# Layer-1 output projection: reordering of the row-4 contributions of the first two column tiles, with the bank waits, start flags and `out_open` increments of `out_part` adjusted

A Trainium2 kernel in raw Bass, reviewed for correctness before it was run.

## The reference

~~~python
import math
import jax, jax.numpy as jnp
from jax import lax
import numpy as np
D_MODEL = 1024
BATCH = 1
SEQ = 512
DEPTH = 2
MEM_LEN = 256
N_MIXERS = 2
X_HEADS = 4
X_HEAD_DIM = 64
X_WIDTH = X_HEADS * X_HEAD_DIM
MIX_WIDTH = D_MODEL - X_WIDTH
M_HEADS = 4
M_HEAD_DIM = MIX_WIDTH // M_HEADS
M_CHUNK = 64
CONV_W = 4
D_HEADS = 6
D_HEAD_DIM = MIX_WIDTH // (2 * D_HEADS)
Q_BLOCK = 128
ROPE_THETA = 10000.0
FFN_HIDDEN = ((-(-8 * D_MODEL // 3)) + 255) // 256 * 256
A_IN = 4 * MIX_WIDTH + 2 * M_HEADS + X_WIDTH
B_IN = 3 * MIX_WIDTH + X_WIDTH
N_A = (DEPTH + 1) // 2
N_B = DEPTH // 2
kernel_name = "hybrid_mlstm_diffattn_memxattn"
def rmsnorm(x, g, eps=1e-6):
    xf = x.astype(jnp.float32)
    y = xf * lax.rsqrt(jnp.mean(xf * xf, axis=-1, keepdims=True) + eps)
    return (y * g.astype(jnp.float32)).astype(x.dtype)
def rope(x, pos):
    d = x.shape[-1]
    half = d // 2
    inv = jnp.power(ROPE_THETA, -jnp.arange(half, dtype=jnp.float32) * 2.0 / d)
    ang = pos.astype(jnp.float32)[..., None] * inv
    cos = jnp.cos(ang)[:, :, None, :]
    sin = jnp.sin(ang)[:, :, None, :]
    xf = x.astype(jnp.float32)
    x1, x2 = xf[..., :half], xf[..., half:]
    return jnp.concatenate([x1 * cos - x2 * sin, x2 * cos + x1 * sin], axis=-1).astype(x.dtype)
def causal_depthwise_conv(x, w, b):
    C = x.shape[-1]
    y = lax.conv_general_dilated(x, w[:, None, :].astype(x.dtype), window_strides=(1,),
                                 padding=[(CONV_W - 1, 0)],
                                 dimension_numbers=('NWC', 'WIO', 'NWC'),
                                 feature_group_count=C)
    return y + b.astype(x.dtype)
def mlstm_chunkwise(q, k, v, i_pre, f_pre):
    B, S, H, d = q.shape
    L = M_CHUNK
    NC = S // L
    to_chunks = lambda t: t.astype(jnp.float32).reshape(B, NC, L, H, d).transpose(1, 0, 3, 2, 4)
    qc, kc, vc = to_chunks(q), to_chunks(k), to_chunks(v)
    ic = i_pre.astype(jnp.float32).reshape(B, NC, L, H).transpose(1, 0, 3, 2)
    log_f = jax.nn.log_sigmoid(f_pre.astype(jnp.float32)).reshape(B, NC, L, H).transpose(1, 0, 3, 2)
    bc = jnp.cumsum(log_f, axis=-1)
    causal = jnp.tril(jnp.ones((L, L), dtype=bool))
    def step(carry, inp):
        C, n, m = carry
        qj, kj, vj, ij, bj = inp
        Dm = bj[..., :, None] - bj[..., None, :] + ij[..., None, :]
        Dm = jnp.where(causal, Dm, -jnp.inf)
        inter = bj + m[..., None]
        m_row = jnp.maximum(inter, jnp.max(Dm, axis=-1))
        Wt = jnp.exp(Dm - m_row[..., None])
        sc = jnp.exp(inter - m_row)
        Sw = jnp.einsum('bhld,bhsd->bhls', qj, kj) * Wt
        num = sc[..., None] * jnp.einsum('bhld,bhde->bhle', qj, C) + jnp.einsum('bhls,bhse->bhle', Sw, vj)
        den = sc * jnp.einsum('bhld,bhd->bhl', qj, n) + jnp.sum(Sw, axis=-1)
        h = num / jnp.maximum(jnp.abs(den), jnp.exp(-m_row))[..., None]
        m_new = m_row[..., -1]
        g = bj[..., -1:] - bj + ij
        wk = jnp.exp(g - m_new[..., None])
        decay = jnp.exp(bj[..., -1] + m - m_new)
        C_new = decay[..., None, None] * C + jnp.einsum('bhs,bhsd,bhse->bhde', wk, kj, vj)
        n_new = decay[..., None] * n + jnp.einsum('bhs,bhsd->bhd', wk, kj)
        return (C_new, n_new, m_new), h
    init = (jnp.zeros((B, H, d, d), jnp.float32), jnp.zeros((B, H, d), jnp.float32),
            jnp.zeros((B, H), jnp.float32))
    _, hs = lax.scan(step, init, (qc, kc, vc, ic, bc))
    return hs.transpose(1, 0, 3, 2, 4).reshape(B, S, H, d)
def mlstm_mixer(h, w_in, conv_w, conv_b, gate_b, head_norm):
    B, S, _ = h.shape
    p = h @ w_in
    qk_raw = p[..., :2 * MIX_WIDTH]
    v = p[..., 2 * MIX_WIDTH:3 * MIX_WIDTH]
    o = p[..., 3 * MIX_WIDTH:4 * MIX_WIDTH]
    gates = p[..., 4 * MIX_WIDTH:4 * MIX_WIDTH + 2 * M_HEADS] + gate_b.astype(p.dtype)
    xq = p[..., 4 * MIX_WIDTH + 2 * M_HEADS:]
    qk = jax.nn.silu(causal_depthwise_conv(qk_raw, conv_w, conv_b))
    q = qk[..., :MIX_WIDTH].reshape(B, S, M_HEADS, M_HEAD_DIM)
    k = qk[..., MIX_WIDTH:].reshape(B, S, M_HEADS, M_HEAD_DIM) * (M_HEAD_DIM ** -0.5)
    v = v.reshape(B, S, M_HEADS, M_HEAD_DIM)
    i_pre, f_pre = gates[..., :M_HEADS], gates[..., M_HEADS:]
    hs = mlstm_chunkwise(q, k, v, i_pre, f_pre)
    hs = rmsnorm(hs, head_norm).reshape(B, S, MIX_WIDTH).astype(h.dtype)
    return hs * jax.nn.sigmoid(o), xq
def diff_attention(h, positions, w_in, q_norm, k_norm, lam_vecs, subln, lambda_init):
    B, S, _ = h.shape
    p = h @ w_in
    q = p[..., :MIX_WIDTH].reshape(B, S, 2 * D_HEADS, D_HEAD_DIM)
    k = p[..., MIX_WIDTH:2 * MIX_WIDTH].reshape(B, S, 2 * D_HEADS, D_HEAD_DIM)
    v = p[..., 2 * MIX_WIDTH:3 * MIX_WIDTH].reshape(B, S, D_HEADS, 2 * D_HEAD_DIM)
    xq = p[..., 3 * MIX_WIDTH:]
    q = rope(rmsnorm(q, q_norm), positions)
    k = rope(rmsnorm(k, k_norm), positions)
    lv = lam_vecs.astype(jnp.float32)
    lam = jnp.exp(jnp.sum(lv[0] * lv[1])) - jnp.exp(jnp.sum(lv[2] * lv[3])) + lambda_init
    qh = q.transpose(0, 2, 1, 3)
    kh = k.transpose(0, 2, 1, 3)
    vh = v.transpose(0, 2, 1, 3)
    NB = S // Q_BLOCK
    qb = qh.reshape(B, 2 * D_HEADS, NB, Q_BLOCK, D_HEAD_DIM).transpose(2, 0, 1, 3, 4)
    key_idx = jnp.arange(S)
    scale = D_HEAD_DIM ** -0.5
    def block(args):
        qblk, bi = args
        s = jnp.einsum('bhqd,bhkd->bhqk', qblk, kh).astype(jnp.float32) * scale
        q_idx = bi * Q_BLOCK + jnp.arange(Q_BLOCK)
        s = jnp.where(key_idx[None, :] <= q_idx[:, None], s, -jnp.inf)
        pr = jax.nn.softmax(s, axis=-1).reshape(B, D_HEADS, 2, Q_BLOCK, S)
        a = (pr[:, :, 0] - lam * pr[:, :, 1]).astype(vh.dtype)
        return jnp.einsum('bhqk,bhke->bhqe', a, vh)
    o = lax.map(block, (qb, jnp.arange(NB)))
    o = o.transpose(1, 0, 3, 2, 4).reshape(B, S, D_HEADS, 2 * D_HEAD_DIM)
    o = rmsnorm(o, subln) * (1.0 - lambda_init)
    return o.reshape(B, S, MIX_WIDTH), xq
def memory_cross_attention(xq, mem, mem_norm, w_mem_kv, q_norm, k_norm):
    B, S, _ = xq.shape
    q = rmsnorm(xq.reshape(B, S, X_HEADS, X_HEAD_DIM), q_norm)
    kv = rmsnorm(mem, mem_norm) @ w_mem_kv
    M = kv.shape[1]
    k = rmsnorm(kv[..., :X_WIDTH].reshape(B, M, X_HEADS, X_HEAD_DIM), k_norm)
    v = kv[..., X_WIDTH:].reshape(B, M, X_HEADS, X_HEAD_DIM)
    s = jnp.einsum('bshd,bmhd->bhsm', q, k).astype(jnp.float32) * (X_HEAD_DIM ** -0.5)
    pr = jax.nn.softmax(s, axis=-1).astype(v.dtype)
    return jnp.einsum('bhsm,bmhd->bshd', pr, v).reshape(B, S, X_WIDTH)
def setup_inputs(seed: int = 0) -> dict:
    key = jax.random.key(seed)
    ks = jax.random.split(key, 32)
    f32 = jnp.float32
    nrm = lambda k, shape, s: jax.random.normal(k, shape, f32) * s
    gain = lambda k, shape: 1.0 + 0.02 * jax.random.normal(k, shape, f32)
    x = jax.random.normal(ks[0], (BATCH, SEQ, D_MODEL), f32)
    mem = jax.random.normal(ks[1], (BATCH, MEM_LEN, D_MODEL), f32)
    offset = jax.random.randint(ks[2], (BATCH, 1), 0, 1024, dtype=jnp.int32)
    positions = offset + jnp.arange(SEQ, dtype=jnp.int32)[None, :]
    i_bias = 0.1 * jax.random.normal(ks[22], (N_A, M_HEADS), f32)
    f_bias = jnp.linspace(3.0, 6.0, M_HEADS, dtype=f32)[None, :] + 0.1 * jax.random.normal(ks[23], (N_A, M_HEADS), f32)
    return {
        "x": x,
        "mem": mem,
        "positions": positions,
        "norm1": gain(ks[3], (DEPTH, D_MODEL)),
        "w_out": nrm(ks[4], (DEPTH, D_MODEL, D_MODEL), D_MODEL ** -0.5),
        "xq_norm": gain(ks[5], (DEPTH, X_HEAD_DIM)),
        "xk_norm": gain(ks[6], (DEPTH, X_HEAD_DIM)),
        "mem_norm": gain(ks[7], (DEPTH, D_MODEL)),
        "w_mem_kv": nrm(ks[8], (DEPTH, D_MODEL, 2 * X_WIDTH), D_MODEL ** -0.5),
        "norm2": gain(ks[9], (DEPTH, D_MODEL)),
        "w_gate_up": nrm(ks[10], (DEPTH, D_MODEL, 2 * FFN_HIDDEN), D_MODEL ** -0.5),
        "w_down": nrm(ks[11], (DEPTH, FFN_HIDDEN, D_MODEL), FFN_HIDDEN ** -0.5),
        "a_w_in": nrm(ks[12], (N_A, D_MODEL, A_IN), D_MODEL ** -0.5),
        "a_conv_w": nrm(ks[13], (N_A, CONV_W, 2 * MIX_WIDTH), CONV_W ** -0.5),
        "a_conv_b": nrm(ks[14], (N_A, 2 * MIX_WIDTH), 0.02),
        "a_gate_b": jnp.concatenate([i_bias, f_bias], axis=-1),
        "a_head_norm": gain(ks[15], (N_A, M_HEADS, M_HEAD_DIM)),
        "b_w_in": nrm(ks[16], (N_B, D_MODEL, B_IN), D_MODEL ** -0.5),
        "b_q_norm": gain(ks[17], (N_B, D_HEAD_DIM)),
        "b_k_norm": gain(ks[18], (N_B, D_HEAD_DIM)),
        "b_lambda": nrm(ks[19], (N_B, 4, D_HEAD_DIM), 0.1),
        "b_subln": gain(ks[20], (N_B, 2 * D_HEAD_DIM)),
    }
def reference(x, mem, positions, norm1, w_out, xq_norm, xk_norm, mem_norm, w_mem_kv, norm2,
              w_gate_up, w_down, a_w_in, a_conv_w, a_conv_b, a_gate_b, a_head_norm,
              b_w_in, b_q_norm, b_k_norm, b_lambda, b_subln):
    for i in range(DEPTH):
        j = i // N_MIXERS
        h = rmsnorm(x, norm1[i])
        if i % N_MIXERS == 0:
            mix, xq = mlstm_mixer(h, a_w_in[j], a_conv_w[j], a_conv_b[j], a_gate_b[j], a_head_norm[j])
        else:
            lambda_init = 0.8 - 0.6 * math.exp(-0.3 * i)
            mix, xq = diff_attention(h, positions, b_w_in[j], b_q_norm[j], b_k_norm[j],
                                     b_lambda[j], b_subln[j], lambda_init)
        xo = memory_cross_attention(xq, mem, mem_norm[i], w_mem_kv[i], xq_norm[i], xk_norm[i])
        x = x + jnp.concatenate([mix, xo], axis=-1) @ w_out[i]
        h = rmsnorm(x, norm2[i])
        gu = h @ w_gate_up[i]
        x = x + (jax.nn.silu(gu[..., :FFN_HIDDEN]) * gu[..., FFN_HIDDEN:]) @ w_down[i]
    return x
_drawn_inputs = setup_inputs
def setup_inputs(seed=0):
    import zlib
    import numpy as np
    out = dict(_drawn_inputs(seed))
    spreads = {}
    factors = {'xq_norm': 8.0,
     'xk_norm': 8.0,
     'mem_norm': 8.0,
     'norm2': 2.951,
     'a_conv_b': 7.073,
     'a_head_norm': 4.744,
     'b_q_norm': 8.0,
     'b_k_norm': 8.0,
     'b_subln': 6.802}
    for name, (base, spread) in spreads.items():
        noise = np.random.default_rng([zlib.crc32(name.encode()), seed]).standard_normal(out[name].shape)
        drawn = base * np.exp(spread * noise) if base else spread * noise
        out[name] = __import__('jax').numpy.asarray(drawn.astype(out[name].dtype))
    for name, factor in factors.items():
        out[name] = (out[name] * factor).astype(out[name].dtype)
    return out
~~~

## The kernel before

This version gave wrong values:

~~~text
output 0 (1, 512, 1024): relative error 6.870e-02 (under 2e-2 is asked for); farthest at (0, 20, 110): 11.681028366088867 for 19.142818450927734
~~~

Parts that the change does not touch are left out, as marked.

~~~python
import math
from contextlib import ExitStack
import concourse.bass as bass
import numpy as np
from concourse import mybir
F32 = mybir.dt.float32
F32R = mybir.dt.float32r
I32 = mybir.dt.int32
ALU = mybir.AluOpType
ACT = mybir.ActivationFunctionType
AX = mybir.AxisListType
P = 128
D = 1024
SEQ = 512
MEM = 256
KD = D // P
NT = SEQ // P
MT_TILES = MEM // P
MIX = 768
XW = 256
XH_DIM = 64
MH = 4
MHD = MIX // MH
VW = MHD + 1
CONV = 4
QKC = 2 * MIX // P
MC = MIX // P
FFN = 2816
HC = FFN // P
A_IN = 4 * MIX + 2 * MH + XW
B_IN = 3 * MIX + XW
GATE_COL = 4 * MIX
XQ_COL_A = 4 * MIX + 2 * MH
LAMBDA_INIT = 0.8 - 0.6 * math.exp(-0.3 * 1)
EPS = 1e-6
RAW = 4
SPLIT = 3
R_N1, R_N2, R_MN, R_CW, R_CB, R_HN, R_SL, R_XQ, R_XK, R_BQ, R_BK = 0, 16, 32, 48, 96, 108, 114, 115, 117, 119, 120
N_PRM = 121
C_ID, C_BD, C_ROT, C_NEG, C_BIG, C_SEL, C_GSEL, C_INV = 0, 128, 256, 384, 512, 640, 640 + MH * P, 640 + MH * P + 8
N_CON = C_INV + 1
# ... lines 42 to 60 left out
PROJ = (("q", 0), ("q", 1), ("v", 0), ("v", 1), ("m", 0), ("q", 2), ("m", 1), ("q", 3), ("m", 2), ("q", 4), ("m", 3),
        ("v", 2), ("q", 5), ("m", 4), ("q", 6), ("m", 5), ("v", 3), ("q", 7), ("m", 6), ("q", 8), ("m", 7), ("v", 4),
        ("q", 9), ("q", 10), ("q", 11), ("v", 5))
T_XA = len(PROJ)
T_O = T_XA + 2
T_OUT = [T_O + MC, 0]
SEG = [(0, 8), (8, 8), (16, 6)]
N_FFN = 2 * HC + KD * len(SEG)
T_FFN = [T_OUT[0] + KD, 0]
T_B = T_FFN[0] + N_FFN
T_XB = T_B + 2
T_OUT[1] = T_B + 3 * MC + 2
T_FFN[1] = T_OUT[1] + KD
N_TILES = T_FFN[1] + N_FFN
T_Z = N_TILES
OUT_ROWS = [[0, 1, 2, 3, 4, 5, 6, 7], [0, 1, 2, 3, 4, 6, 7]]
OPEN = 5
# ... lines 78 to 93 left out
def tile_k(n):
    for layer in range(2):
        for s, (_, nh) in enumerate(SEG):
            down = seg_base(layer, s) + 2 * nh
            if down <= n < down + KD:
                return nh
    return len(OUT_ROWS[1]) if T_OUT[1] <= n < T_OUT[1] + KD else 8
def hybrid_trunk(nc, x_t, mem_t, positions, wt, wg_cols, a_gate_b, b_lambda, prm_cols, con, out):
    ctx = ExitStack()
    with ctx:
        def sb(name, shape, dt=F32, scope=ctx):
            return scope.enter_context(nc.sbuf_tensor(name, shape, dt))
        def sem(name):
            return ctx.enter_context(nc.semaphore(name))
        PS = ctx.enter_context(nc.psum_tensor("PS", [P, 8, 512], F32))
        xT = sb("xT", [P, KD, SEQ])
        Hh = sb("Hh", [P, KD, SEQ], F32R)
        Hl = sb("Hl", [P, KD, SEQ], F32R)
        Ah = sb("Ah", [P, 8, SEQ], F32R)
        Al = sb("Al", [P, 8, SEQ], F32R)
        w_raw = sb("w_raw", [P, RAW, 8, P])
        w_hi = sb("w_hi", [P, SPLIT, 8, P], F32R)
        w_lo = sb("w_lo", [P, SPLIT, 8, P], F32R)
        cn = sb("cn", [P, N_CON])
# ... lines 118 to 140 left out
        QK = sb("QK", [P, QKC, SEQ], scope=sA)
        V = sb("V", [P, NT, MH * VW], scope=sA)
        KZ = sb("KZ", [P, 2, SEQ], scope=sA)
# ... lines 144 to 159 left out
        SO = sb("SO", [P, MC, SEQ], scope=sA)
        xqA = sb("xqA", [P, 2, SEQ], scope=sA)
        WT = sb("WT", [P, 1280], scope=sA)
# ... lines 163 to 165 left out
        QKP = sb("QKP", [P, 2, 2, SEQ], scope=sB)
        VB = sb("VB", [P, 2, NT, P], scope=sB)
        PB = sb("PB", [P, 2, 1280], scope=sB)
        ATB = sb("ATB", [P, NT, SEQ], scope=sB)
        QKR = sb("QKR", [P, 2, SEQ], scope=sB)
        QS = sb("QS", [P, 2, SEQ], scope=sB)
        QT = sb("QT", [P, 2, SEQ], scope=sB)
        QR = sb("QR", [P, 2, SEQ], scope=sB)
# ... lines 174 to 185 left out
        XPB = sb("XPB", [P, SEQ], scope=sB)
# ... lines 187 to 325 left out
        FULL = [0, 2, 3, 5]
        HALF = [(1, 0), (1, 64), (4, 0), (4, 64)]
        HALF_CHUNK = [1, 4]
        MB_BANK = [5, 4, 4, 4]
        W_OFF = [0, 512, 896, 1152]
        V_PIECE = []
# ... lines 332 to 334 left out
        V_DONE = [sum(len(p) for p in V_PIECE[:c + 1]) for c in range(MC)]
        DONE_MC = (MH - 1) * MHD // P
        S_BANK = [2, 3, 6, 7]
        SS_BANK, XA_BANK = 7, 5
        CV_BANK = [5, 7]
# ... lines 340 to 344 left out
        X_SQ = [[t512[0], t512[2]], [t512[0], t512[1]]]
        X_P = [slots(flat(QK[:, 6:10]), MEM), slots(flat(V[:])[:, 0:2048], MEM)]
        X_PT = [t512[4:8], [QK[:, 10], QK[:, 11]] + slots(flat(V[:])[:, 2048:3072], SEQ)]
        X_BANK = [0, 4]
        XSS_BANK = [2, 2]
        C_P = slots(XPB[:], MEM) + slots(t512[7], MEM)
        C_PT = t512[0:2]
        C_BANK = [2, 3]
# ... lines 353 to 356 left out
        X_NM, X_RS, X_RQ = [nmA, nmX], [rsA, rsX], [rqA, rqB]
        MIXED = [QK[:, c] for c in range(MC)]
# ... lines 359 to 396 left out
        def _(pool):
# ... lines 398 to 401 left out
            for i in range(4):
                w = slice(2 * i, 2 * i + 2)
                pool.wait_ge(q0_in[i], 16)
                nc.gpsimd.tensor_scalar(w_hi[:, 0, w], w_raw[:, 0, w], 0.0, 1.0, ALU.add, ALU.mult).then_inc(w_round, 1)
                pool.wait_ge(w_round, i + 1)
                nc.gpsimd.tensor_tensor(w_lo[:, 0, w], w_raw[:, 0, w], w_hi[:, 0, w].bitcast(F32),
                                        ALU.subtract).then_inc(w_split if i == 3 else q0_split, 1)
                if i == 0:
# ... lines 410 to 415 left out
            for n in range(1, N_TILES):
                raw, sl, nk = n % RAW, slot_of(n), tile_k(n)
                pool.wait_ge(w_in[raw], (n // RAW + (raw > 0)) * 16)
                if T_OUT[1] + 2 <= n < T_OUT[1] + 2 + OPEN:
                    pool.wait_ge(out_open, n - T_OUT[1] - 1)
                elif n >= SPLIT:
                    pool.wait_ge(dense_done, used_for(n))
                nc.gpsimd.tensor_scalar(w_hi[:, sl, 0:nk], w_raw[:, raw, 0:nk], 0.0, 1.0, ALU.add,
                                        ALU.mult).then_inc(w_round, 1)
                pool.wait_ge(w_round, n + 4)
                for i in range(0, nk, 2):
                    w = slice(i, min(i + 2, nk))
                    lo = nc.gpsimd.tensor_tensor(w_lo[:, sl, w], w_raw[:, raw, w], w_hi[:, sl, w].bitcast(F32),
                                                 ALU.subtract)
                lo.then_inc(w_split, 1)
                if n == T_OUT[1]:
                    pool.wait_ge(z_in, 16)
                    nc.gpsimd.tensor_scalar(w_hi[:, 2], wz_raw[:], 0.0, 1.0, ALU.add, ALU.mult).then_inc(z_round, 1)
                    pool.wait_ge(z_round, 1)
                    for i in range(0, 8, 2):
                        w = slice(i, i + 2)
                        lo = nc.gpsimd.tensor_tensor(w_lo[:, 2, w], wz_raw[:, w], w_hi[:, 2, w].bitcast(F32), ALU.subtract)
                    lo.then_inc(z_split, 1)
        @block.scalar
        def _(act):
# ... lines 441 to 482 left out
            def mem_hi(l):
                for k in range(KD):
                    nc.scalar.activation(flat(Ah[:, 4 * l:4 * l + 4])[:, k * MEM:(k + 1) * MEM],
                                         mT[:, k], ACT.Copy,
                                         scale=gcol[:, R_MN + 8 * l + k:R_MN + 8 * l + k + 1]).then_inc(mhi, 1)
# ... lines 488 to 609 left out
            def mixer_hi(c0, c1):
                for c in range(c0, c1):
                    act.wait_ge(mix_t, c + 1)
                    nc.scalar.activation(Ah[:, c], MIXED[c], ACT.Copy).then_inc(mix_hi, 1)
            for h in range(MH):
                head_weights(h)
# ... lines 616 to 628 left out
            def cross_exp(c):
                for hd in range(2):
                    if hd == 1 and c == 1:
                        cross_p(0)
                    for t in range(NT):
# ... lines 634 to 649 left out
            def cross_hi(c):
                act.wait_ge(xo_done, c + 1)
                nc.scalar.activation(Ah[:, MC + c], PS[:, X_BANK[c]], ACT.Copy).then_inc(xo_hi, 1)
            cross_exp(0)
            cross_exp(1)
# ... lines 655 to 665 left out
            def ffn(l):
                n0 = l * HC
                for s, (h0, nh) in enumerate(SEG):
                    base = seg_base(l, s)
                    with act.Fori(0, nh) as i:
                        act.wait_ge(dense_free, i * 2 + (base + 1))
                        nc.scalar.activation(tmp[0][:, 0:SEQ], tmp[1][:, 0:SEQ], ACT.Silu).then_inc(silu_done, 1)
                        act.wait_ge(gu_ready, i + (n0 + h0 + 1))
                        nc.scalar.activation(Ah[:, bass.ds(i, 1)], tmp[3][:, 0:SEQ].rearrange("p (a n) -> p a n", a=1),
                                             ACT.Copy).then_inc(f_hi, 1)
                    if l == 0 and s == 1:
                        act.wait_ge(ang, 1)
                        nc.scalar.activation(sinT[:], QT[:, 0], ACT.Sin).then_inc(trig, 1)
# ... lines 679 to 723 left out
            def b_at(c, u):
                t = NT - 1 - u
                act.wait_ge(bt_done, 4 * c + u + 1)
                if c >= 1 and u == 0:
                    act.wait_ge(bpv, c)
                nc.scalar.activation(ATB[:, 0:t + 1, t * P:(t + 1) * P],
# ... lines 730 to 739 left out
            def b_hi(c):
                act.wait_ge(bo_turn, c + 1)
                nc.scalar.activation(Ah[:, c], PS[:, 5], ACT.Copy, scale=gx[:, 2:3]).then_inc(bmix_hi, 1)
            def c_exp(x):
                for t in range(NT):
# ... lines 745 to 762 left out
            def c_hi(x):
                r = 64 * (x % 2)
                act.wait_ge(co_done, x + 1)
                nc.scalar.activation(Ah[r:r + 64, MC + x // 2], PS[r:r + 64, C_BANK[1]], ACT.Copy).then_inc(co_hi, 1)
            b_sq(0)
            cross_sq(1, 0)
# ... lines 769 to 806 left out
        def _(dve):
# ... lines 808 to 833 left out
            def mem_lo(l):
                for k in range(KD):
                    dve.wait_ge(mhi, 8 * l + k + 1)
                    lo, hi = (flat(A[:, 4 * l:4 * l + 4])[:, k * MEM:(k + 1) * MEM] for A in (Al, Ah))
                    nc.vector.scalar_tensor_tensor(lo, mT[:, k], col(R_MN + 8 * l + k), hi.bitcast(F32),
                                                   ALU.mult, ALU.subtract).then_inc(mg_ready, 1)
# ... lines 840 to 912 left out
            F, L = tmp[0][0:MH, 0:SEQ], tmp[1][0:MH, 0:SEQ]
# ... lines 914 to 1016 left out
            def mixer_lo(c0, c1):
                for c in range(c0, c1):
                    dve.wait_ge(mix_hi, c + 1)
                    nc.vector.tensor_tensor(Al[:, c], MIXED[c], Ah[:, c].bitcast(F32), ALU.subtract).then_inc(mix_lo, 1)
            for h in range(MH):
                head_diag(h)
# ... lines 1023 to 1054 left out
            def cross_lo(c):
                dve.wait_ge(xo_hi, c + 1)
                nc.vector.tensor_tensor(Al[:, MC + c], PS[:, X_BANK[c]], Ah[:, MC + c].bitcast(F32),
                                        ALU.subtract).then_inc(xo_ready, 1)
            cross_max(0)
# ... lines 1060 to 1066 left out
            cross_lo(1)
            def x_add(n, k, bank):
                dve.wait_ge(dense_done, n + 1)
                nc.vector.tensor_tensor(xT[:, k], xT[:, k], PS[:, bank], ALU.add).then_inc(dense_free, 1)
            def x_phase(base, grow):
                for k in range(KD):
# ... lines 1073 to 1077 left out
            MAGIC = 1.5 * 2 ** 23
            pf, an, kk = QR[:, 0], QR[:, 1], QT[:, 1]
            def angle_step(k):
                if k == 0:
                    dve.wait_ge(pos_in, 16)
                    link(nc.vector.tensor_copy(pf, posi[:]))
                elif k == 1:
                    link(nc.vector.tensor_scalar(an, pf, cn[:, C_INV:C_INV + 1], None, ALU.mult))
                elif k == 2:
                    link(nc.vector.tensor_scalar(kk, an, 1.0 / (2 * math.pi), MAGIC, ALU.mult, ALU.add))
                elif k == 3:
                    link(nc.vector.tensor_scalar(kk, kk, MAGIC, None, ALU.subtract))
                elif k < 7:
                    link(nc.vector.scalar_tensor_tensor(an, kk, -(C1, C2, C3)[k - 4], an, ALU.mult, ALU.add))
                else:
                    nc.vector.tensor_scalar(QT[:, 0], an, 3.1415925, -3.1415925, ALU.min, ALU.max).then_inc(ang, 1)
            def ffn(l, grow):
                n0 = l * HC
                for s, (h0, nh) in enumerate(SEG):
                    base = seg_base(l, s)
                    f0 = n0 + h0
                    with dve.Fori(0, nh) as i:
# ... lines 1100 to 1107 left out
                        one = tmp[3][:, 0:SEQ].rearrange("p (a n) -> p a n", a=1)
                        nc.vector.tensor_tensor(Al[:, bass.ds(i, 1)], one, Ah[:, bass.ds(i, 1)].bitcast(F32),
                                                ALU.subtract).then_inc(f_ready, 1)
                    down = base + 2 * nh
                    if l == 0 and s == 0:
                        for k in range(KD):
                            x_add(down + k, k, bank_of(down + k))
                            angle_step(k)
                    elif s + 1 < len(SEG):
                        with dve.Fori(0, KD // 2) as i:
                            for j in range(2):
# ... lines 1119 to 1121 left out
                                nc.vector.tensor_tensor(xk_, xk_, PS[:, b:b + 1], ALU.add).then_inc(dense_free, 1)
                    elif grow is not None:
                        x_phase(down, grow)
                    else:
# ... lines 1126 to 1176 left out
            def b_lo(c):
                dve.wait_ge(bmix_hi, c + 1)
                nc.vector.scalar_tensor_tensor(Al[:, c], PS[:, 5], gx[:, 2:3], Ah[:, c].bitcast(F32), ALU.mult,
                                               ALU.subtract).then_inc(bmix_lo, 1)
            def c_max(x):
# ... lines 1182 to 1190 left out
            def c_lo(x):
                r = 64 * (x % 2)
                dve.wait_ge(co_hi, x + 1)
                nc.vector.tensor_tensor(Al[r:r + 64, MC + x // 2], PS[r:r + 64, C_BANK[1]],
                                        Ah[r:r + 64, MC + x // 2].bitcast(F32), ALU.subtract).then_inc(co_ready, 1)
            for c in range(MC):
                last = c + 1 == MC
# ... lines 1198 to 1244 left out
        def _(pe):
            def mm(out_, a, b, start=True, stop=True):
                return nc.tensor.matmul(out_, a, b, start=start, stop=stop)
            def tile(i, n0, hi, lo, nk=8, step=2, ready=None, n=SEQ, after=None):
                sl, bank = slot_of(n0), bank_of(n0)
                pe.wait_ge(w_split, i * step + (n0 + 1))
                if n0 >= 3:
                    pe.wait_ge(dense_free, i * step + freed_for(n0))
                for k in range(nk):
                    if ready:
                        for s_, v_ in ready(k):
                            pe.wait_ge(s_, v_)
                    for j, (w, a) in enumerate(((w_hi, hi), (w_hi, lo), (w_lo, hi))):
                        last = mm(PS[:, bank, 0:n], w[:, sl, k], a(k), start=(k == 0 and j == 0), stop=(k == nk - 1 and j == 2))
                    if k == nk - 1:
                        last.then_inc(dense_done, 1)
# ... lines 1261 to 1264 left out
            def a_tile(n0, i=0, ready=None, nk=8, after=None):
                tile(i, n0, lambda k: Ah[:, k], lambda k: Al[:, k], nk=nk, ready=ready, after=after)
            def m_tile(i, after=None):
                l = i // 4
                def part(A):
                    return lambda k: A[:, 4 * l:4 * l + 4].rearrange("p a n -> p (a n)")[:, k * MEM:(k + 1) * MEM]
                tile(0, at_tile("m", i), part(Ah), part(Al), n=MEM, after=after,
                     ready=(lambda k: [(mg_ready, 8 * l + k + 1)]) if i % 4 == 0 else None)
            def k_ss(l):
# ... lines 1274 to 1301 left out
            for k in range(KD):
                pe.wait_ge(h_hi, k + 1)
                if k % 2 == 0:
                    pe.wait_ge(w_split if k == 6 else q0_split, 1 if k == 6 else k // 2 + 1)
                mm(PS[:, 0], w_hi[:, 0, k], Hh[:, k], start=k == 0, stop=False)
                mm(PS[:, 0], w_lo[:, 0, k], Hh[:, k], start=False, stop=False)
                pe.wait_ge(wg_ready, 1)
                mm(PS[:, 6], wg[:, k], Hh[:, k], start=k == 0, stop=False)
                pe.wait_ge(h_ready, k + 1)
                last = mm(PS[:, 0], w_hi[:, 0, k], Hl[:, k], start=False, stop=k == KD - 1)
                if k == KD - 1:
                    last.then_inc(dense_done, 1)
                last = mm(PS[:, 6], wg[:, k], Hl[:, k], start=False, stop=k == KD - 1)
            last.then_inc(g_done, 1)
            def q_tile(c, after=None):
# ... lines 1317 to 1372 left out
            def head_scores(h):
# ... lines 1374 to 1383 left out
                for s in range(NT):
                    o = PS[:, S_BANK[s], s * P:SEQ]
                    if h >= 1:
                        pe.wait_ge(p_ready, NT * (h - 1) + s + 1)
                    if h >= 1 and s >= 2:
                        pe.wait_ge(hout, 2 * h)
                    if h == 0 and s == NT - 1:
                        pe.wait_ge(qk_ready, QKC)
                    mm(o, QK[:, MC + f, s * P:(s + 1) * P], QK[:, f, s * P:SEQ], stop=False)
                    kz = KZ[:, HALF_CHUNK.index(c)] if r else QK[:, MC + c]
                    mm(o, kz[:, s * P:(s + 1) * P], QK[:, c, s * P:SEQ], start=False).then_inc(s_done, 1)
            def head_pv(h):
                pe.wait_ge(wt_ready, 7 * h + 7)
# ... lines 1397 to 1421 left out
            def cross_ss(l, c, t):
                if t == 0:
                    pe.wait_ge(xq_sq, 2 * l + c + 1)
                if l == 0 and c == 0 and t == 0:
                    pe.wait_ge(p_ready, NT * (MH - 1) + 1)
                j = 2 * (NT * c + t)
                last = mm(PS[:, XSS_BANK[l], j:j + 2], X_SQ[l][c][:, t * P:(t + 1) * P], half_sel)
                if c == 1 and t == NT - 1:
                    last.then_inc(xq_ss, 1)
            fill = [T_XA, T_XA + 1] + [T_O + c for c in range(MC)]
            for h in range(MH):
                def in_first(k):
                    if h == 0 and k == 2:
                        v_tr(MC - 1)
                    if h == MH - 1 and 3 <= k < 3 + NT:
                        cross_ss(0, 0, k - 3)
                        cross_ss(0, 1, k - 3)
# ... lines 1439 to 1456 left out
                    hd, mt = b // 2, b % 2
                    pe.wait_ge(xp_second if hd else xp_ready, 4 * c + 4)
                    for t in range(NT):
                        last = nc.tensor.transpose(PS[:, X_BANK[c] + b, t * P:(t + 1) * P],
                                                   X_P[c][4 * hd + t][:, mt * P:(mt + 1) * P], ident)
                    last.then_inc(xpt_done, 1)
            def cross_pv(c):
                for hd in range(2):
                    for mt in range(MT_TILES):
                        pe.wait_ge(xpt_ready, 4 * c + 2 * hd + mt + 1)
                        last = mm(PS[64 * hd:64 * hd + 64, X_BANK[c]], xv[:, 0, mt, (2 * c + hd) * 64:(2 * c + hd + 1) * 64],
                                  X_PT[c][2 * hd + mt], start=mt == 0, stop=mt == 1)
                last.then_inc(xo_done, 1)
            pe.wait_ge(dense_free, T_OUT[0])
            pe.wait_ge(xq_std, 1)
            pe.wait_ge(p_ready, NT * MH)
            cross_s(0)
            pe.wait_ge(hn_low, 2 * MH)
            pe.wait_ge(hn_high, 2 * MH)
            pe.wait_ge(hout, 2 * MH)
            cross_s(1)
            cross_t(0)
            cross_t(1)
            cross_pv(0)
            cross_pv(1)
            pe.wait_ge(xo_ready, 1)
            a_tile(T_OUT[0], ready=lambda k: [(mix_lo, k + 1)] if k < MC else [(xo_ready, k - MC + 1)])
            a_tile(T_OUT[0] + 1)
            with pe.Fori(1, KD // 2) as i:
                a_tile(T_OUT[0], i)
                a_tile(T_OUT[0] + 1, i)
            def ffn(l):
                n0 = l * HC
                for s, (h0, nh) in enumerate(SEG):
                    base = seg_base(l, s)
                    if s == 0:
                        h_tile(base, ready=lambda k: [(h_ready, KD * (2 * l + 1) + k + 1)])
                        x_ss(2 * l + 1)
                        h_tile(base + 1)
                    with pe.Fori(1 if s == 0 else 0, nh) as i:
                        h_tile(base, i)
                        h_tile(base + 1, i)
                    down = base + 2 * nh
                    a_tile(down, nk=nh, ready=lambda k: [(f_ready, n0 + h0 + k + 1)])
                    a_tile(down + 1, nk=nh)
                    with pe.Fori(1, KD // 2) as i:
                        a_tile(down, i, nk=nh)
                        a_tile(down + 1, i, nk=nh)
            ffn(0)
            h_tile(T_B, ready=lambda k: [(h_ready, 2 * KD + k + 1)])
            x_ss(2)
            h_tile(T_B + 1)
            h_tile(T_XB)
            h_tile(T_XB + 1)
            def b_ss(c, a, t):
                if a == 0 and t == 0:
                    pe.wait_ge(bsq, c + 1)
                    if c >= 1:
                        pe.wait_ge(bexp, 8 * c)
                j = 2 * (NT * a + t)
                last = mm(PS[:, 6, j:j + 2], QS[:, a, t * P:(t + 1) * P], half_sel)
                if a == 1 and t == NT - 1:
                    last.then_inc(bss, 1)
            def b_kbc(c, t):
                if t == 0:
                    pe.wait_ge(bn_ready, c + 1)
                last = nc.tensor.transpose(PS[:, 7, t * P:(t + 1) * P], t512[4][:, t * P:(t + 1) * P], ident)
                if t == NT - 1:
                    last.then_inc(bk_bc, 1)
            def b_oturn(c, t):
                if t == 0:
                    pe.wait_ge(bo_norm, c + 1)
                last = nc.tensor.transpose(PS[:, 5, t * P:(t + 1) * P], t512[5][:, t * P:(t + 1) * P], ident)
                if t == NT - 1:
                    last.then_inc(bo_turn, 1)
            def b_vt(c):
                pe.wait_ge(dense_free, bv_tile(c) + 1)
                pe.wait_ge(bat_ready, 4 * c + 3 if c < MC - 1 else 4 * c)
                for t in range(NT):
                    last = nc.tensor.transpose(PS[:, 2, t * P:(t + 1) * P], t512[2 + c % 2][:, t * P:(t + 1) * P], ident)
                last.then_inc(bvt_done, 1)
            def b_s(c, u):
                t, b = NT - 1 - u, 6 - 2 * (u % 2)
                if u == 0:
                    pe.wait_ge(bkr, c + 1)
                if u == 1 and c >= 1:
                    pe.wait_ge(bmix_lo, c)
                if u >= 2:
                    pe.wait_ge(bexp, 2 * (4 * c + u - 2) + 2)
                for hd in range(2):
                    r = 64 * hd
                    last = mm(PS[:, b + hd, 0:(t + 1) * P], QR[r:r + 64, 0, t * P:(t + 1) * P], QR[r:r + 64, 1, 0:(t + 1) * P])
                last.then_inc(bs_done, 1)
            def b_t(c, u):
                t = NT - 1 - u
                pe.wait_ge(ba_ready, 4 * c + u + 1)
                x = cross_iter(c)
                if u == 0 and x is not None:
                    pe.wait_ge(ct_ready, 2 * x + 1)
                elif u == 0:
                    pe.wait_ge(*((bv_ready, MC) if c else (xq_std, 2)))
                if u == 1 and x is not None:
                    pe.wait_ge(co_ready, x + 1)
                if u >= 2:
                    pe.wait_ge(bat_ready, 4 * c + u - 1)
                for k in range(t + 1):
                    last = nc.tensor.transpose(PS[:, 2 + u % 2, k * P:(k + 1) * P], PB[:, 0, W_OFF[u] + k * P:W_OFF[u] + (k + 1) * P], ident)
                last.then_inc(bt_done, 1)
            def b_pv(c):
                pe.wait_ge(bat_ready, 4 * c + 4)
                pe.wait_ge(bv_ready, c + 1)
                for t in range(NT):
                    for k in range(t + 1):
                        last = mm(PS[:, 4, t * P:(t + 1) * P], ATB[:, k, t * P:(t + 1) * P], VB[:, c % 2, k], start=k == 0, stop=k == t)
                last.then_inc(bpv, 1)
            def c_s(x):
                r = 64 * (x % 2)
                pe.wait_ge(bv_ready, x + 1)
                pe.wait_ge(bat_ready, 4 * x + 4)
                for t in range(NT):
                    last = mm(PS[:, C_BANK[t // 2], (t % 2) * MEM:(t % 2 + 1) * MEM], xqB[r:r + 64, x // 2, t * P:(t + 1) * P],
                              xk[r:r + 64, 1, x // 2])
                    if t % 2:
                        last.then_inc(cs_done, 1)
            def c_t(x):
                pe.wait_ge(cp_ready, 4 * x + 4)
                for mt in range(MT_TILES):
                    for t in range(NT):
                        last = nc.tensor.transpose(PS[:, C_BANK[mt], t * P:(t + 1) * P], C_P[t][:, mt * P:(mt + 1) * P], ident)
                    last.then_inc(ct_done, 1)
            def c_pv(x):
                r = 64 * (x % 2)
                for mt in range(MT_TILES):
                    pe.wait_ge(ct_ready, 2 * x + 2)
                    last = mm(PS[r:r + 64, C_BANK[1]], xv[:, 1, mt, x * 64:(x + 1) * 64], C_PT[mt], start=mt == 0, stop=mt == 1)
                last.then_inc(co_done, 1)
            def out_part(j, rows, after=None):
                n = T_OUT[1] + j
                sl, bank = slot_of(n), out_bank(j)
                pe.wait_ge(w_split, n + 1)
                if j < 2:
                    pe.wait_ge(dense_free, freed_for(n))
                elif j < 4:
                    pe.wait_ge(bexp, 8 * MC - 2)
                elif j == 4:
                    pe.wait_ge(bat_ready, 4 * MC)
                else:
                    pe.wait_ge(dense_free, T_OUT[1] + (1, 2, 3)[j - 5])
                for i, k in enumerate(rows):
                    w = OUT_ROWS[1].index(k)
                    pe.wait_ge(*((bmix_lo, k + 1) if k < MC else (co_ready, 2 * (k - MC) + 2)))
                    mm(PS[:, bank], w_hi[:, sl, w], Ah[:, k], start=i == 0, stop=False)
                    mm(PS[:, bank], w_hi[:, sl, w], Al[:, k], start=False, stop=False)
                    last = mm(PS[:, bank], w_lo[:, sl, w], Ah[:, k], start=False, stop=False)
                    if i == len(rows) - 1:
                        last.then_inc(out_open, 1)
                    if after:
                        after(i)
            def out_close(j):
                k = MC - 1
                pe.wait_ge(bmix_lo, MC)
                pe.wait_ge(z_split, 1)
                mm(PS[:, out_bank(j)], w_hi[:, 2, j], Ah[:, k], start=False, stop=False)
                mm(PS[:, out_bank(j)], w_hi[:, 2, j], Al[:, k], start=False, stop=False)
                mm(PS[:, out_bank(j)], w_lo[:, 2, j], Ah[:, k], start=False, stop=True).then_inc(dense_done, 1)
            for c in range(MC):
                x = cross_iter(c)
                def in_q(k):
                    if c >= 1 and k < 2:
                        b_t(c - 1, 2 + k)
                    if c >= 1 and k == 2:
                        b_vt(c - 1)
                    if k < NT:
                        b_ss(c, 0, k)
                        b_ss(c, 1, k)
                    if c >= 1 and k == 4:
                        b_pv(c - 1)
                    if c == 0 and k in (4, 5):
                        for t in range(NT):
                            cross_ss(1, k - 4, t)
                    if x is not None and k == 6:
                        c_s(x)
                def in_k(k):
                    if k < 2:
                        b_kbc(c, 2 * k)
                        b_kbc(c, 2 * k + 1)
                    if c >= 1 and k in (2, 3):
                        b_oturn(c - 1, 2 * (k - 2))
                        b_oturn(c - 1, 2 * (k - 2) + 1)
                    if k == 4:
                        b_s(c, 0)
                    if k == 7:
                        if x is not None:
                            c_t(x)
                        b_s(c, 1)
                def in_v(k):
                    if k in (0, 2):
                        b_s(c, 2 + k // 2)
                    if x is not None and k == 3:
                        c_pv(x)
                    if k in (5, 6):
                        b_t(c, k - 5)
                def fill_1(i):
                    if i in (1, 2, 4):
                        b_s(c, i - i // 4)
                    if i == 6:
                        b_vt(c)
                def fill_2(i):
                    if i in (0, 1, 3, 4):
                        b_t(c, (0, 1, 2, 2, 3)[i])
                if c < MC - 1:
                    h_tile(bq_tile(c + 1), after=in_q)
                    h_tile(bq_tile(c + 1) + 1, after=in_k)
                    h_tile(bv_tile(c), after=in_v)
                else:
                    h_tile(bv_tile(c), after=in_q)
                    out_part(0, (0, 1, 2, 3, 6, 7), after=in_k)
                    out_part(1, (0, 1, 2, 3, 6, 7, 4), after=fill_1)
                    out_part(2, OUT_ROWS[1], after=fill_2)
                    out_part(3, OUT_ROWS[1], after=lambda i: b_pv(c) if i == 0 else None)
            def last_turn(i):
                if i == 2:
                    for t in range(NT):
                        b_oturn(MC - 1, t)
            out_part(4, OUT_ROWS[1], after=last_turn)
            for j in range(OPEN):
                out_close(j)
            for j in range(OPEN, KD):
                out_part(j, OUT_ROWS[1])
                out_close(j)
            ffn(1)
_ROWS = ['norm1', 'norm2', 'mem_norm', 'a_conv_w', 'a_conv_b', 'a_head_norm', 'b_subln']
_HALF_ROWS = ['xq_norm', 'xk_norm', 'b_q_norm', 'b_k_norm']
def weight_tiles(w_out, w_mem_kv, w_gate_up, w_down, a_w_in, b_w_in):
    aw, bw = a_w_in[0], b_w_in[0]
    t = np.zeros((N_TILES + 1, P, 8, P), np.float32)
    def put(n, w, r0, col):
        nk = tile_k(n)
        t[n, :, 0:nk] = w[r0:r0 + nk * P, col:col + P].reshape(nk, P, P).transpose(1, 0, 2)
    for n, (kind, i) in enumerate(PROJ):
        if kind == "m":
            put(n, w_mem_kv[i // 4], 0, (i % 4) * P)
        else:
            put(n, aw, 0, i * P if kind == "q" else 2 * MIX + i * P)
    for j in range(2):
        put(T_XA + j, aw, 0, XQ_COL_A + j * P)
    for j in range(MC):
        put(T_O + j, aw, 0, 3 * MIX + j * P)
    for c in range(MC):
        for j, n in enumerate((bq_tile(c), bq_tile(c) + 1, bv_tile(c))):
            put(n, bw, 0, j * MIX + c * P)
    for j in range(2):
        put(T_XB + j, bw, 0, 3 * MIX + j * P)
    for l in range(2):
        rows = w_out[l].reshape(KD, P, KD, P)
        for j in range(KD):
            t[T_OUT[l] + j, :, 0:len(OUT_ROWS[l])] = rows[OUT_ROWS[l], :, j].transpose(1, 0, 2)
        for s, (h0, nh) in enumerate(SEG):
            base = seg_base(l, s)
            for j in range(2 * nh):
                put(base + j, w_gate_up[l], 0, (h0 + j // 2) * P + (j % 2) * FFN)
            for j in range(KD):
                put(base + 2 * nh + j, w_down[l], h0 * P, j * P)
    t[T_Z] = w_out[1].reshape(KD, P, KD, P)[MC - 1]
    return t
def columns(a):
    rows = np.asarray(a)
    return np.ascontiguousarray(rows.T.reshape(KD, P, rows.shape[0]).transpose(1, 0, 2))
def kernel(**inputs):
    import numpy as _np
    import concourse.bacc as _bacc
    from concourse import mybir as _mybir
    from concourse.bass_utils import run_bass_kernel_spmd as _run
    nc = _bacc.Bacc("TRN2", target_bir_lowering=False, num_devices=1, dynamic_dma_scratch_size=1024)
    a = {name: _np.asarray(value) for name, value in inputs.items()}
    rows = [a[name].reshape(-1, P) for name in _ROWS]
    rows += [_np.concatenate([a[name]] * 2, axis=1) for name in _HALF_ROWS]
    gates = a["a_w_in"][0][:, GATE_COL:GATE_COL + 8]
    laid = [("x_t", columns(a["x"][0])),
            ("mem_t", columns(a["mem"][0])),
            ("positions", _np.ascontiguousarray(a["positions"])),
            ("wt", weight_tiles(a["w_out"], a["w_mem_kv"], a["w_gate_up"], a["w_down"], a["a_w_in"], a["b_w_in"])),
            ("wg", _np.ascontiguousarray(gates.reshape(KD, P, 8).transpose(1, 0, 2))),
            ("a_gate_b", _np.ascontiguousarray(a["a_gate_b"])),
            ("b_lambda", _np.ascontiguousarray(a["b_lambda"])),
            ("prm", _np.ascontiguousarray(_np.concatenate(rows).T)),
            ("constants", constants())]
    arrays, args = {}, []
    for name, v in laid:
        arrays[f"in_{name}_dram"] = v
        args.append(nc.dram_tensor(f"in_{name}_dram", v.shape, _mybir.dt.from_np(v.dtype), kind="ExternalInput").ap())
    args.append(nc.dram_tensor("out_0_dram", (P, KD, SEQ), _mybir.dt.float32, kind="ExternalOutput").ap())
    hybrid_trunk(nc, *args)
    r = _run(nc, [arrays], core_ids=[0])
    y = r.results[0]["out_0_dram"]
    return _np.ascontiguousarray(y.transpose(2, 1, 0).reshape(1, SEQ, D))
~~~

## The change

Output tile 0 of the second layer's projection never received the contribution of mixer row 4. The change opens tiles 0 and 1 with rows 0, 1, 2, 3, 6 and 7, which are ready early, and adds row 4 to each with a second call of `out_part`. A continuing call skips the bank wait, accumulates instead of starting a group, and takes part in the count that tells Pool a weight slot has been used. `b_vt` of the last head moves behind the two added calls.

~~~diff
--- before.py
+++ after.py
@@ -1593,9 +1593,11 @@
             def out_part(j, rows, after=None):
                 n = T_OUT[1] + j
                 sl, bank = slot_of(n), out_bank(j)
                 pe.wait_ge(w_split, n + 1)
-                if j < 2:
+                if rows[0]:
+                    pass
+                elif j < 2:
                     pe.wait_ge(dense_free, freed_for(n))
                 elif j < 4:
                     pe.wait_ge(bexp, 8 * MC - 2)
                 elif j == 4:
@@ -1604,12 +1606,12 @@
                     pe.wait_ge(dense_free, T_OUT[1] + (1, 2, 3)[j - 5])
                 for i, k in enumerate(rows):
                     w = OUT_ROWS[1].index(k)
                     pe.wait_ge(*((bmix_lo, k + 1) if k < MC else (co_ready, 2 * (k - MC) + 2)))
-                    mm(PS[:, bank], w_hi[:, sl, w], Ah[:, k], start=i == 0, stop=False)
+                    mm(PS[:, bank], w_hi[:, sl, w], Ah[:, k], start=k == 0, stop=False)
                     mm(PS[:, bank], w_hi[:, sl, w], Al[:, k], start=False, stop=False)
                     last = mm(PS[:, bank], w_lo[:, sl, w], Ah[:, k], start=False, stop=False)
-                    if i == len(rows) - 1:
+                    if i == len(rows) - 1 and (j or rows[0]):
                         last.then_inc(out_open, 1)
                     if after:
                         after(i)
             def out_close(j):
@@ -1658,10 +1660,8 @@
                         b_t(c, k - 5)
                 def fill_1(i):
                     if i in (1, 2, 4):
                         b_s(c, i - i // 4)
-                    if i == 6:
-                        b_vt(c)
                 def fill_2(i):
                     if i in (0, 1, 3, 4):
                         b_t(c, (0, 1, 2, 2, 3)[i])
                 if c < MC - 1:
@@ -1670,9 +1670,12 @@
                     h_tile(bv_tile(c), after=in_v)
                 else:
                     h_tile(bv_tile(c), after=in_q)
                     out_part(0, (0, 1, 2, 3, 6, 7), after=in_k)
-                    out_part(1, (0, 1, 2, 3, 6, 7, 4), after=fill_1)
+                    out_part(1, (0, 1, 2, 3, 6, 7), after=fill_1)
+                    out_part(0, (4,))
+                    out_part(1, (4,))
+                    b_vt(c)
                     out_part(2, OUT_ROWS[1], after=fill_2)
                     out_part(3, OUT_ROWS[1], after=lambda i: b_pv(c) if i == 0 else None)
             def last_turn(i):
                 if i == 2:
~~~

## The check

The check is the build for the chip, then a run in the instruction-level simulator with its race detector on. The run must end, and the outputs must be finite and agree with the reference within bounds. The ways it can end:

A. it passes
B. a data race: two accesses to the same memory (SBUF, PSUM or DRAM) that nothing orders, a PSUM bank conflict among them
C. a semaphore race: a wait that different increments can meet, or an increment or clear that is not ordered with a wait and can change what the wait sees
D. deadlock or hang: instructions wait on each other for ever, whether the build finds the cycle, the simulator stops, or the run times out
E. NaN or inf turns up in an output or on the way
F. wrong values: finite, but they differ from the reference by more than the check allows
G. a read of memory that was never written or still holds another tile's data, or an access out of bounds
H. the build refuses the kernel: no space, an operand or instruction that the hardware rules do not allow, or a check of the builder such as low-precision accumulation
I. the chip stops the program with an error

## The review, before the run

**What the old version lacked.** `OUT_ROWS[1]` is 0, 1, 2, 3, 4, 6, 7, and row 5 is added by `out_close` from the separate tile in slot 2. The old `out_part(0, (0, 1, 2, 3, 6, 7), ...)` left out row 4 for columns 0 to 127. That fits the reported worst element at column 110. The new calls restore the arithmetic.

**PSUM groups.** `start=k == 0` starts a group only on row 0, which comes first in every opening call. The calls with `(4,)` and `out_close` do not start. The Trainium skill's PSUM page says a matmul without the first flag adds where the written bit is set, so resuming bank `out_bank(0)` after work in other banks is sound. Skipping the bank wait is safe, because the first call already owns the bank. Safe.

**Row 4's activations.** `b_s(c, 1)` in `fill_1` already waits for `bmix_lo` at 5, and the `(4,)` calls wait for the same value. Safe.

**`b_vt(5)`.** It follows row 4 of tile 1, as before. It still waits for `dense_free` and for `bat_ready` at 20. The `fill_1` indices 1, 2 and 4 all occur within six rows. Safe.

**Weight slots and `out_open` (least trusted).** Slot 2 is written with the Z tile at `n == T_OUT[1]`, and `out_close` reads it for all eight columns. The eight projection tiles therefore share slots 0 and 1. Pool guards reuse with `pool.wait_ge(out_open, n - T_OUT[1] - 1)`, so tiles 2 to 6 wait for 1 to 5. That count is right only if `out_open` equals the number of tiles whose weights are fully used.

The new condition is `i == len(rows) - 1 and (j or rows[0])`. In PE order the count becomes:

- `out_part(0, (0, 1, 2, 3, 6, 7))`: both terms are 0, no increment.
- `out_part(1, (0, 1, 2, 3, 6, 7))`: `j` is 1, so `out_open` becomes 1.
- `out_part(0, (4,))`: 2.
- `out_part(1, (4,))`: 3.
- `out_part(2)`, `out_part(3)`, `out_part(4)`: 4, 5, 6.

Tile 1 increments twice, and its first increment comes before either row-4 read. Pool then passes the wait of 1 for tile 2 and runs `nc.gpsimd.tensor_scalar(w_hi[:, sl, 0:nk], ...)` with `nk` 7. That range covers index 4.

PE next reads `w_hi[:, sl, 4]` and `w_lo[:, sl, 4]` for tile 0, and then for tile 1. Whichever of slots 0 and 1 tile 2 takes, its old row 4 is still unread when `out_open` is 1. Nothing orders Pool's write after that read. Pool's other waits are `w_in`, for the raw tile's arrival, and `w_round`, for its own rounding; neither involves PE.

The same lead of one persists. Tile 3 is released at 2, before row 4 of tile 1. Tile 4 is released at 3, before tile 2 has been read at all. Tiles 5 and 6 are released before tiles 3 and 4 are read. The numbers would be wrong too, but the unordered accesses come first.

**Deadlock.** The change drops the `out_open` increment of tile 0's opening call and adds one to each `(4,)` call; in PE order each value that Pool waits for still comes before the call that waits for the tile it releases. PE's `w_split` thresholds are unchanged, and for the `(4,)` calls they are already met. No cycle found.

**Semaphore race.** Every `out_open` increment shown comes from PE matmuls in program order, so no competing producer appears. The fault lies in what the count means.

**Build, bounds, NaN.** Row 4 maps to index 4 of 7, written for every tile. Shapes and dtypes match the existing matmuls.

Chances: A 4%, B 86%, C 2%, D 2%, E 1%, F 4%, G 1%, H 0%, I 0%.

Forecast: B

## The result

The version failed with a data race.

~~~text
RaceCondition: Single-core race (core 0)
WRITE(w_hi) without proper synchronization with prior op READ(w_hi) which is PE instruction #3672, but this WRITE is only synchronized with PE instructions through #3670.
Prior Instruction I-7736 :  PE Matmult out=[dt.float32@PS_set:[[4096, 128], [1, 512]]] in=[dt.float32r@Al_set+2048:[[4096, 128], [1, 512]], dt.float32r@w_hi_set+512:[[3072, 128], [1, 128]]] start_tensor_calc=False stop_tensor_calc=False tile_size=(128, 128) tile_position=(0, 0) 
Current Instruction I-1565 :  PL TensorScalarPtr wait:S[out_open]>=1 out=[dt.float32r@w_hi_set:[[3072, 128], [1, 896]]] in=[dt.float32@w_raw_set:[[4096, 128], [1, 896]], 0, 1] op0=AluOpType.add reverse0=False op1=AluOpType.mult reverse1=False apply_transpose=False is_tensor_scalar_addr=False is_scalar_tensor_tensor=False is_tensor_tensor_scan=False negate_second_output=False  update:S[w_round]++1
~~~

## The repair

A later version passed the same check. Against the failing version:

~~~diff
--- before.py
+++ after.py
@@ -1604,19 +1604,19 @@
                     pe.wait_ge(bat_ready, 4 * MC)
                 else:
                     pe.wait_ge(dense_free, T_OUT[1] + (1, 2, 3)[j - 5])
                 for i, k in enumerate(rows):
                     w = OUT_ROWS[1].index(k)
                     pe.wait_ge(*((bmix_lo, k + 1) if k < MC else (co_ready, 2 * (k - MC) + 2)))
                     mm(PS[:, bank], w_hi[:, sl, w], Ah[:, k], start=k == 0, stop=False)
                     mm(PS[:, bank], w_hi[:, sl, w], Al[:, k], start=False, stop=False)
                     last = mm(PS[:, bank], w_lo[:, sl, w], Ah[:, k], start=False, stop=False)
-                    if i == len(rows) - 1 and (j or rows[0]):
+                    if i == len(rows) - 1 and (j >= 2 or rows[0]):
                         last.then_inc(out_open, 1)
                     if after:
                         after(i)
             def out_close(j):
                 k = MC - 1
                 pe.wait_ge(bmix_lo, MC)
                 pe.wait_ge(z_split, 1)
                 mm(PS[:, out_bank(j)], w_hi[:, 2, j], Ah[:, k], start=False, stop=False)
                 mm(PS[:, out_bank(j)], w_hi[:, 2, j], Al[:, k], start=False, stop=False)
~~~

## Why

`out_open` tells Pool how many projection tiles PE has finished reading. Pool's loop uses it with `pool.wait_ge(out_open, n - T_OUT[1] - 1)`, so tile 2 waits for 1, tile 3 for 2, and so on to tile 6 with 5. Tile 2 takes the slot of tile 0, tile 3 that of tile 1, and so on. The value must therefore be 1 only when tile 0 is fully read, and 2 only when tile 1 is too.

The change splits tiles 0 and 1 into two calls each, and PE issues them as opening 0, opening 1, row 4 of tile 0, row 4 of tile 1. The increment should come only from the second call of each tile. The line written for that is `if i == len(rows) - 1 and (j or rows[0]):`. It holds back the opening call of tile 0, where both terms are 0. For the opening call of tile 1, `j` is 1, so the term is true and the increment fires.

The failing count in PE order is: opening 0 gives none, opening 1 gives 1, row 4 of tile 0 gives 2, row 4 of tile 1 gives 3, and tiles 2, 3 and 4 give 4, 5 and 6. Every release of Pool through `out_open` is one tile too early.

The tool message matches. The write is Pool's `tensor_scalar`, waiting for `S[out_open]>=1`, over 896 elements from the start of `w_hi`. That is tile 2 with `nk` 7, filling slot 0. The read is at `w_hi_set+512`, index 4 of slot 0, against `Al_set+2048`, row 4 of `Al`. It is the second of the three matmuls in a `(4,)` call.

The write is ordered only through PE instruction #3670, and the read is #3672. If #3670 is the incrementing matmul of opening 1, then #3671 and #3672 are the first two matmuls of `out_part(0, (4,))`. That fits tile 0 in slot 0. The body of `slot_of` is left out, but a read for tile 1 would lie three matmuls further on.

The repair is one condition: `(j >= 2 or rows[0])`. Both opening calls start with row 0 and have `j` below 2, so neither increments. The `(4,)` calls have `rows[0]` of 4 and give 1 and 2. Tiles 2, 3 and 4 start with row 0 but have `j >= 2`, and give 3, 4 and 5. Each wait from 1 to 5 is now met by the last matmul that uses the slot in question. `last` is the `w_lo` matmul, behind both `w_hi` reads.

This cures the fault. The increment moves behind the reads it announces, and the repaired version also passed the value comparison. Everything else in the change stays: the `start=k == 0` flag, the skipped bank wait, the two `(4,)` calls and the moved `b_vt`. All of these stand unaltered in the version that passed.

The run stopped at the one unordered pair that the detector reported. By the count, tile 3 could overwrite tile 1, and tiles 4, 5 and 6 could overwrite tiles 2, 3 and 4. Those conflicts were not run. The message calls the read the prior operation and the write the current one, so it does not show a wrong weight being read. Nor does the evidence show how far the output would have been off.

## On a chip

It can do harm on a chip. The Trainium skill's architecture page calls unsynchronised concurrent access to the same memory a real hazard, so if Pool wins, PE multiplies by weights of a later tile and the output is silently wrong. Whether Pool wins in a given run is a matter of timing that was not run.

## The review in hindsight

The review named the failing case and its cause. The deciding step was to list the six values of `out_open` in PE order instead of checking only that the total covers Pool's last wait. "Tile 1 increments twice, and its first increment comes before either row-4 read" describes the pair in the message: Pool's wait of 1 against the row-4 read of slot 0.

It did not need `slot_of`: it argued that whichever of slots 0 and 1 tile 2 takes, the old row 4 there is unread when the count is 1. The message then showed slot 0.

One step rested on more than was printed. The review said that neither `w_in` nor `w_round` involves PE, but what gates the DMA behind `w_in` is in lines left out. The tool result confirms that no such ordering existed.

## What to carry to other kernels

When one call that signals completion is split into several, list the value of its completion semaphore after each call in program order, and beside each value write what the waiter may overwrite. An increment that releases an item must not fire before the last access of that item has completed, and a count of items needs it once per item; here an extra early one made every later release through `out_open` one item early, and showed up as a race and not as a deadlock. Evaluate a flag such as `j or rows[0]` for every call that is made, the ones between the two extremes included.
